# A change to a kernel

A Trainium2 kernel in Tile. Each change is traced through the code before it is run; then its result is given, and at the end why.

## The inputs

From the reference program:

~~~python
D_MODEL = 1024
BATCH = 1
SEQ = 128
DEPTH = 2
DEC_BATCH = 1
DEC_SEQ = 1024
PAST_LEN = 128
GRID_W = 64
N_EVEN = (DEPTH + 1) // 2
N_ODD = DEPTH // 2
EPS = 1e-6
H_A = 4
DH_A = D_MODEL // 8
W_A = H_A * DH_A
CHUNK_A = 128
FORGET_BIAS = 3.0
HQ_B = 8
HKV_B = 2
G_B = HQ_B // HKV_B
DH_B = D_MODEL // 16
W_B = HQ_B * DH_B
QBLOCK = 128
ROPE_THETA = 10000.0
H_C = 16
DH_C = D_MODEL // 16
W_C = H_C * DH_C
WIN_R_MAX = 8
WIN_C = 16
EVEN_SIZES = (W_A, W_A, W_A, W_A, 4 * H_A, W_B, HKV_B * DH_B, HKV_B * DH_B, W_A + W_B)
IN_EVEN = 4 * W_A + 4 * H_A + W_B + 2 * HKV_B * DH_B + W_A + W_B
IN_ODD = 4 * W_C
kernel_name = 'hybrid_mlstm_gqa_natten_diffusion_step'
_drawn_inputs = setup_inputs
def setup_inputs(seed: int = 0) -> dict:
    key = jax.random.key(seed)
    ks = jax.random.split(key, 32)
    nrm = lambda k, shape, s=1.0: s * jax.random.normal(k, shape, jnp.float32)
    gate_offset = jnp.tile(jnp.repeat(jnp.array([0.0, FORGET_BIAS], jnp.float32), H_A), 2)
    return {
        'x_prompt': nrm(ks[0], (BATCH, SEQ, D_MODEL)),
        'x_sample': nrm(ks[1], (DEC_BATCH, DEC_SEQ, D_MODEL)),
        'state_mlstm_C': nrm(ks[2], (DEC_BATCH, N_EVEN, 2, H_A, DH_A, DH_A), 0.1),
        'state_mlstm_n': nrm(ks[3], (DEC_BATCH, N_EVEN, 2, H_A, DH_A), 0.1),
        'state_mlstm_m': nrm(ks[4], (DEC_BATCH, N_EVEN, 2, H_A)),
        'cache_gqa_k': nrm(ks[5], (DEC_BATCH, N_EVEN, HKV_B, PAST_LEN, DH_B)),
        'cache_gqa_v': nrm(ks[6], (DEC_BATCH, N_EVEN, HKV_B, PAST_LEN, DH_B)),
        'cache_na_k': nrm(ks[7], (DEC_BATCH, N_ODD, H_C, PAST_LEN, DH_C)),
        'cache_na_v': nrm(ks[8], (DEC_BATCH, N_ODD, H_C, PAST_LEN, DH_C)),
        'c': nrm(ks[9], (DEC_BATCH, D_MODEL)),
        'c_ctx': nrm(ks[10], (D_MODEL,)),
        'w_mod': nrm(ks[11], (DEPTH, D_MODEL, 3 * D_MODEL), 0.5 * D_MODEL ** -0.5),
        'b_mod': nrm(ks[12], (DEPTH, 3 * D_MODEL), 0.01),
        'g_pre': 1.0 + nrm(ks[13], (DEPTH, D_MODEL), 0.05),
        'g_post': 1.0 + nrm(ks[14], (DEPTH, D_MODEL), 0.05),
        'w_in_ab': nrm(ks[15], (N_EVEN, D_MODEL, IN_EVEN), D_MODEL ** -0.5),
        'b_gates_ab': gate_offset + nrm(ks[16], (N_EVEN, 4 * H_A), 0.1),
        'g_hnorm_a': 1.0 + nrm(ks[17], (N_EVEN, W_A), 0.05),
        'g_qnorm_b': 1.0 + nrm(ks[18], (N_EVEN, DH_B), 0.05),
        'g_knorm_b': 1.0 + nrm(ks[19], (N_EVEN, DH_B), 0.05),
        'w_out_ab': nrm(ks[20], (N_EVEN, W_A + W_B, D_MODEL), (W_A + W_B) ** -0.5),
        'w_in_c': nrm(ks[21], (N_ODD, D_MODEL, IN_ODD), D_MODEL ** -0.5),
        'rpb_c': nrm(ks[22], (N_ODD, H_C, 2 * WIN_R_MAX - 1, 2 * WIN_C - 1), 0.1),
        'w_out_c': nrm(ks[23], (N_ODD, W_C, D_MODEL), W_C ** -0.5),
    }
def setup_inputs(seed=0):
    import zlib
    import numpy as np
    out = dict(_drawn_inputs(seed))
    spreads = {}
    factors = {'state_mlstm_C': 5.92,
     'state_mlstm_n': 21.922,
     'state_mlstm_m': 6.874,
     'cache_gqa_k': 8.0,
     'cache_gqa_v': 6.962,
     'g_post': 2.746,
     'g_hnorm_a': 4.561,
     'g_qnorm_b': 8.0,
     'rpb_c': 4.813}
    for name, (base, spread) in spreads.items():
        noise = np.random.default_rng([zlib.crc32(name.encode()), seed]).standard_normal(out[name].shape)
        drawn = base * np.exp(spread * noise) if base else spread * noise
        out[name] = __import__('jax').numpy.asarray(drawn.astype(out[name].dtype))
    for name, factor in factors.items():
        out[name] = (out[name] * factor).astype(out[name].dtype)
    return out
~~~

## The kernel

This version passes the check below. Parts that the changes do not touch are left out, as marked.

~~~python
import itertools
from contextlib import ExitStack, contextmanager
import numpy as np
import concourse.bass as bass
import concourse.tile as tile
from concourse import mybir
from concourse._compat import with_exitstack
F32 = mybir.dt.float32
F32R = mybir.dt.float32r
AF = mybir.ActivationFunctionType
ALU = mybir.AluOpType
AX = mybir.AxisListType
PSUM = bass.MemoryType.PSUM
DRAM = bass.MemoryType.DRAM
P = 128
D = 1024
KB = D // P
T = 1152
NT = 9
NC = 3
CW = 384
HA = 4
DHB = 64
EPS = 1e-6
NEG = -1e30
NSLOT = 35
BANKS = {"pj": 2, "s": 3, "tr": 1, "ptr": 1, "o": 1}
TOKG = ((2576, 256, "kv"), (2064, 256, "q0"), (2320, 256, "q1"))
def chunk_order(d):
    return list(range(8)) if d == 0 else list(range(7, -1, -1))
class Kern:
    def __init__(self, ctx, tc, a, dbg):
        self.tc, self.nc, self.a, self.dbg = tc, tc.nc, a, dbg
        mk = lambda n, **k: ctx.enter_context(tc.tile_pool(name=n, bufs=1, **k))
        self.cp = mk("const")
        self.up = mk("slots")
        self.wp = mk("stage")
        self.sp = mk("small")
        self.dp = mk("scratch", space=DRAM)
        self.pp = mk("psum", space=PSUM)
        self.uid = 0
        self.flip = 0
        self.turn = 0
    @contextmanager
    def phase(self, n, *tags):
        with self.tc.tile_pool(name=self.name(n), bufs=1, reuse_waits="tile") as tp:
            self.tp = tp
            for t in tags:
                self.t(*t)
            yield
    def name(self, n):
        self.uid += 1
        return f"{n}_{self.uid}"
    def u(self, shape, dt=F32, n="u"):
        return self.up.tile(shape, dt, tag="u", bufs=NSLOT, name=self.name(n))
    def ytile(self):
        return self.up.tile([P, T], F32, tag="y", bufs=1, name=self.name("y"))
    def st(self, shape, dt=F32, n="st"):
        return self.wp.tile(shape, dt, tag="st", bufs=3, name=self.name(n))
    def t(self, tag, bufs, shape, dt=F32):
        return self.tp.tile(shape, dt, tag=tag, bufs=bufs, name=self.name(tag))
    def sm(self, w, n="sm"):
        return self.sp.tile([P, w], F32, tag=f"sm{(w + 15) // 16}", bufs=16, name=self.name(n))
    def smg(self, w):
        return self.sp.tile([P, 4], F32, tag="smg", bufs=16, name=self.name("smg"))[:, :w]
    def ring(self, n, bufs, more=()):
        ts = [self.u([P, 2, 512], n=n) for _ in range(bufs // 2)] + list(more)
        turn = itertools.cycle([t[:, i] for t in ts for i in range(t.shape[1])])
        return lambda: next(turn)
    def const(self, shape, n, dt=F32):
        return self.cp.tile(shape, dt, tag=n, name=n)
    def ps(self, tag, dt=F32):
        return self.pp.tile([P, 512], dt, tag=tag, bufs=BANKS[tag], name=self.name(tag))
    def evac(self, out, in_):
        self.flip ^= 1
        if self.flip:
            self.nc.scalar.copy(out, in_)
        else:
            self.nc.vector.tensor_copy(out, in_)
    def flipped(self, out, in_):
        self.nc.tensor.transpose(out, in_, self.ident)
    def split(self, hi, lo, src, eng_hi=None, eng_lo=None):
        nc = self.nc
        if eng_hi is nc.vector:
            nc.vector.tensor_copy(hi, src)
        else:
            nc.scalar.copy(hi, src)
        (eng_lo or nc.gpsimd).tensor_tensor(lo, src, hi.bitcast(F32), ALU.subtract)
    def raw(self):
        return self.wp.tile([P, D], F32, tag="raw", bufs=2, name=self.name("raw"))
    def weights(self, src, vec="", raw=None, new=None):
        nc = self.nc
        if raw is None:
            raw = self.raw()
            nc.sync.dma_start(raw, src)
        hi, lo = (new(n) if new else self.u([P, D], F32R, n) for n in ("whi", "wlo"))
        self.split(hi, lo, raw, eng_hi=nc.vector if vec == "hi" else None, eng_lo=nc.vector if vec == "lo" else None)
        return hi, lo
    def rstd(self, out, ss, n):
        nc = self.nc
        w = ss.shape[-1]
        nc.gpsimd.tensor_scalar(out, ss, 1.0 / n, EPS, ALU.mult, ALU.add)
        nc.gpsimd.tensor_tensor(out, out, self.mhalf[:, :w], ALU.pow)
    def setup(self):
        nc, a = self.nc, self.a
# ... lines 106 to 115 left out
        nc.vector.tensor_copy(self.identr, self.ident)
        self.mhalf = self.const([P, 16], "mhalf")
        nc.vector.memset(self.mhalf, -0.5)
        self.zero = self.const([P, 1], "zero")
        nc.vector.memset(self.zero, 0.0)
        th = self.sm(16)
        nc.scalar.activation(th, self.par[:, 0:16], AF.Tanh, scale=0.5)
        sl = self.sm(16)
        nc.vector.scalar_tensor_tensor(sl, th, 1.0, self.par[:, 0:16], ALU.add, ALU.mult)
        self.cT = self.const([P, KB, 32], "cT")
# ... lines 126 to 130 left out
        self.csd = self.dp.tile([2 * KB, P], F32, name="csd")
        self.x1d = self.dp.tile([T, D], F32, name="x1d")
        self.ggd = self.dp.tile([2, KB, 2, P], F32, name="ggd")
        self.rbd = self.dp.tile([HA * NC, 4, CW], F32, name="rbd")
        self.yd = self.dp.tile([8, P, T], F32, name="yd")
        self.gzd = self.dp.tile([4, P, T], F32, name="gzd")
    def cond_rows(self):
        nc, sl = self.nc, self.sl
        nc.vector.tensor_scalar(sl, sl, 0.5, None, ALU.mult)
        pt = self.ps("ptr")
        nc.tensor.transpose(pt[: 2 * KB, :P], sl, self.ident)
        cr = self.st([2 * KB, P], n="cr")
        nc.vector.tensor_copy(cr, pt[: 2 * KB, :P])
        nc.sync.dma_start(self.csd, cr)
    def mod_load(self, g):
        ws = []
        for q in range(2):
            wm = self.u([P, 4, 256], n="wm")
            self.nc.sync.dma_start(wm.rearrange("p a b -> p (a b)"), self.a["w_mod"][g, :, q * D : (q + 1) * D])
            ws.append(wm)
        return ws
    def mod_first(self, k, ws):
        nc = self.nc
        m = self.mod0[:, k]
        pm = self.ps("pj")
        for q, wm in enumerate(ws):
            for kk in range(4):
                b = 32 * kk
                nc.tensor.matmul(pm[b : b + 32, :256], self.cT[:, 4 * q + kk, :], wm[:, kk, :], start=q == 0, stop=q == 1, tile_position=(0, b))
            if q == 0:
                yield
        acc, p2 = self.st([P, 256], n="acc"), pm[:, 256:260]
        nc.scalar.copy(acc, pm[:, :256])
        for j in range(2):
            nc.tensor.matmul(p2[:, 2 * j : 2 * j + 2], acc[:, j * P : (j + 1) * P], self.sel, start=True, stop=True)
        bias = self.par[:, 16 + k : 16 + k + KB + 1 : KB, None].to_broadcast([P, 2, 2])
        nc.vector.tensor_tensor(m, p2.rearrange("p (b r) -> p b r", r=2), bias, ALU.add)
        nc.vector.scalar_tensor_tensor(m[:, 1], m[:, 1], 1.0, self.par[:, 64 + k : 65 + k].to_broadcast([P, 2]), ALU.add, ALU.mult)
    def mod_end(self, m, l, kind, lo=0, hi=KB):
# ... lines 170 to 175 left out
        if kind == 2:
            nc.vector.tensor_tensor(m, m, col(84 + 8 * l), ALU.mult)
            pt = self.ps("ptr")
            nc.tensor.transpose(pt[:16, :P], m.rearrange("p k r -> p (k r)"), self.ident)
            rows = self.st([16, P], n="gr")
            nc.vector.tensor_copy(rows, pt[:16, :P])
            nc.sync.dma_start(self.ggd[l].rearrange("k r p -> (k r) p"), rows)
    def mods_rest(self):
        nc, a = self.nc, self.a
        mp = self.const([P, 2, 4, KB, 2], "mp")
        junk = self.t("mj", 1, [P, 512])
        def load(hf, q):
            w = self.u([P, 2, 512], n="wm")
            nc.sync.dma_start(w.rearrange("p b k -> p (b k)"), a["w_modT"][hf, q])
            return w
        steps = [(hf, q) for hf in range(2) for q in range(16)]
        nxt = load(0, 0)
        for hf in range(2):
            cb = self.t("cb", 1, [P, 2, 512])
            nc.sync.dma_start(cb.rearrange("p r (k f) -> p r k f", f=P), self.csd.rearrange("(o r k) f -> o r k f", o=1, r=2)[:, :, 4 * hf : 4 * hf + 4, :].to_broadcast([P, 2, 4, P]))
            for q in range(16):
# ... lines 197 to 199 left out
                for b in range(2):
                    for r in range(2):
                        nc.vector.tensor_tensor_reduce(junk, w[:, b, :], cb[:, r, :], 1.0, 0.0, ALU.mult, ALU.add, mp[:, hf, q // 4, 2 * (q % 4) + b, r : r + 1])
                yield
        for j, (l, kind) in enumerate(((0, 2), (1, 0), (1, 1), (1, 2))):
            m = self.const([P, KB, 2], f"mod{l}{kind}")
            nc.vector.tensor_tensor(m, mp[:, 0, j], mp[:, 1, j], ALU.add)
            self.mod_end(m, l, kind)
            if kind < 2:
                (self.shift, self.scale)[kind][l] = m
    def chunk(self, n):
        return [(self.u([P, 3, CW], F32R, n + "h"), self.u([P, 3, CW], F32R, n + "l")) for _ in range(3)]
    def norm_in(self, xt, tmp, xn):
        nc = self.nc
        ss = self.sm(1)
        nc.scalar.activation(tmp, xt, AF.Square, accum_out=ss)
        rs = self.sm(1)
        self.rstd(rs, ss, D)
        nc.vector.tensor_scalar(xn, xt, rs, 1.0, ALU.mult, ALU.mult)
    def load_xT(self, c):
        ts = []
        for g in range(3):
            n = 3 if g < 2 else 2
            t = self.u([P, 3, CW], n="xT")
            self.nc.sync.dma_start(t[:, :n].rearrange("p k t -> p (k t)"), self.a["xT"][c, :, 3 * g * CW : (3 * g + n) * CW])
            ts.append(t[:, :n])
        return ts
    def squares(self, xt):
        s = [self.t(f"s{g}", 1, [P, 3, CW])[:, : x.shape[1]] for g, x in enumerate(xt)]
        act = lambda g, a, b: self.nc.scalar.activation(s[g][:, a:b], xt[g][:, a:b], AF.Square)
        dve = lambda g, a: self.nc.vector.tensor_tensor(s[g][:, a], xt[g][:, a], xt[g][:, a], ALU.mult)
        return s, act, dve
    def means(self, pt, n, x):
        for i in range(3):
            o = CW + 3 * n + i
            self.nc.tensor.matmul(pt[:, o : o + 1], x[:, i * P : (i + 1) * P], self.mean, start=True, stop=True)
    def rms_rows(self, pt, n=1):
        nc = self.nc
        rs = self.sm(3)
        nc.vector.tensor_scalar(rs, pt[:, CW : CW + 3], EPS, None, ALU.add)
        for j in range(1, n):
            nc.vector.tensor_tensor(rs, rs, pt[:, CW + 3 * j : CW + 3 * j + 3], ALU.add)
        nc.gpsimd.tensor_tensor(rs, rs, self.mhalf[:, :3], ALU.pow)
        for i in range(3):
            nc.tensor.matmul(pt[:, i * P : (i + 1) * P], rs[:, i : i + 1].to_broadcast([P, P]), self.ident, start=True, stop=True)
        r = self.t("R", 2, [P, CW])
        nc.scalar.copy(r, pt[:, :CW])
        return pt[:, :CW], r
    def rms_cols(self, xt):
        s, act, dve = self.squares(xt)
        for g in range(3):
            act(g, 0, s[g].shape[1])
        for x, y in ((s[0], s[1]), (s[0][:, :2], s[2]), (s[0][:, 0], s[0][:, 1]), (s[0][:, 0], s[0][:, 2])):
            self.nc.vector.tensor_tensor(x, x, y, ALU.add)
        pt = self.ps("ptr")
        self.means(pt, 0, s[0][:, 0])
        return self.rms_rows(pt)
    def rms_first(self, xt, mod):
        add = lambda x, y: self.nc.vector.tensor_tensor(x, x, y, ALU.add)
        s, act, dve = self.squares(xt)
        pt = self.ps("ptr")
        act(0, 0, 3)
        add(s[0][:, 0], s[0][:, 1])
        add(s[0][:, 0], s[0][:, 2])
        self.means(pt, 0, s[0][:, 0])
        act(1, 0, 2)
        dve(1, 2)
        self.means(pt, 1, s[1][:, 2])
        next(mod)
        act(2, 0, 1)
        dve(2, 1)
        add(s[1][:, :2], s[2])
        add(s[1][:, 0], s[1][:, 1])
        self.means(pt, 2, s[1][:, 0])
        for _ in mod:
            pass
        return self.rms_rows(pt, 3)
    def norm_cols(self, h, c, xt, rms, ks, pool=()):
        nc = self.nc
        sh, sc = self.shift[0], self.scale[0]
        for k in ks:
            x, r1 = xt[k // 3][:, k % 3], rms[k > 0 or c > 0]
            f = self.t("full", 4, [P, CW])
            hh, hl = self.act(h, k, c)
            for r, s in ((0, slice(0, CW)),) if c < 2 else ((0, slice(0, 2 * P)), (1, slice(2 * P, CW))):
                s1, s2 = sc[:, k, r : r + 1], sh[:, k, r : r + 1]
                nc.vector.scalar_tensor_tensor(f[:, s], x[:, s], s1, r1[:, s], ALU.mult, ALU.mult)
                if k in pool:
                    nc.scalar.activation(f[:, s], f[:, s], AF.Identity, bias=s2)
                else:
                    nc.scalar.activation(hh[:, s], f[:, s], AF.Identity, bias=s2)
                    nc.vector.scalar_tensor_tensor(hl[:, s], f[:, s], s2, hh[:, s].bitcast(F32), ALU.add, ALU.subtract)
            if k in pool:
                self.split(hh, hl, f)
    def norm_out(self, l, h, i, xn, full):
        nc = self.nc
        r = 0 if i < 8 else 1
        sh, sc = self.shift[l], self.scale[l]
        for g in range(2):
            pt = self.ps(("tr", "ptr")[g])
            for j in range(4):
                k = 4 * g + j
                self.flipped(pt[:, j * P : (j + 1) * P], xn[:, k * P : (k + 1) * P])
            for j in range(4):
                k = 4 * g + j
                o, s1, s2 = pt[:, j * P : (j + 1) * P], sc[:, k, r : r + 1], sh[:, k, r : r + 1]
                if j % 2:
                    nc.scalar.activation(full[:, k, :], o, AF.Identity, scale=s1, bias=s2)
                else:
                    nc.vector.tensor_scalar(full[:, k, :], o, s1, s2, ALU.mult, ALU.add)
        o = (i % 3) * P
        for kt, (hh, hl) in enumerate(h[i // 3]):
            n = 3 if kt < 2 else 2
            f = full[:, 3 * kt : 3 * kt + n, :]
            self.split(hh[:, :n, o : o + P], hl[:, :n, o : o + P], f, eng_lo=(nc.gpsimd, nc.vector, nc.vector)[kt])
    def act(self, h, k, c, lo=0, hi=CW):
        hh, hl = h[c][k // 3]
        return hh[:, k % 3, lo:hi], hl[:, k % 3, lo:hi]
    def feat(self, h, w, evac, chunks=range(NC)):
        for c in chunks:
            ps = self.ps("pj")
            self.feat_part(ps, h, w, c, range(KB))
            evac(c, ps[:, :CW])
    def feat_part(self, ps, h, w, c, ks):
        nc = self.nc
        whi, wlo = w
        for k in ks:
            hh, hl = self.act(h, k, c)
            a, b = whi[:, k * P : (k + 1) * P], wlo[:, k * P : (k + 1) * P]
            nc.tensor.matmul(ps[:, :CW], a, hh, start=k == 0, stop=False)
            nc.tensor.matmul(ps[:, :CW], a, hl, start=False, stop=False)
            nc.tensor.matmul(ps[:, :CW], b, hh, start=False, stop=k == KB - 1)
    def tok(self, h, i, rhs, width):
        c, o = i // 3, (i % 3) * P
        return self.rows_by(lambda k: self.act(h, k, c, o, o + P), rhs, width)
    def rows_by(self, lhs, rhs, width):
        nc = self.nc
        ps = self.ps("pj")
        for k in range(KB):
            hh, hl = lhs(k)
            a, b = rhs(k)
            nc.tensor.matmul(ps[:, :width], hh, a, start=k == 0, stop=False)
            nc.tensor.matmul(ps[:, :width], hh, b, start=False, stop=False)
            nc.tensor.matmul(ps[:, :width], hl, a, start=False, stop=k == KB - 1)
        return ps[:, :width]
    def silu_gate(self, out, ps):
        nc = self.nc
        th = self.st([P, CW], n="th")
        nc.scalar.activation(th, ps, AF.Tanh, scale=0.5)
        nc.gpsimd.tensor_scalar(th, th, 0.5, 0.5, ALU.mult, ALU.add)
        nc.vector.tensor_tensor(out, th, ps, ALU.mult)
    def gates_proj(self, h):
        nc, a = self.nc, self.a
        raw = self.st([P, KB, 16], n="graw")
        nc.sync.dma_start(raw.rearrange("p a b -> p (a b)"), a["w_gate"])
        wg = self.u([P, KB, 64], F32R, "wg")
        nc.vector.memset(wg.bitcast(F32), 0.0)
        self.split(wg[:, :, 0:16], wg[:, :, 32:48], raw)
        gT = self.u([16, T], n="gT")
        def part(ps, c, ks):
            for k in ks:
                hh, hl = self.act(h, k, c)
                nc.tensor.matmul(ps[:64, :CW], wg[:, k, :], hh, start=k == 0, stop=False)
                nc.tensor.matmul(ps[:64, :CW], wg[:, k, :], hl, start=False, stop=k == KB - 1)
        def end(c, ps):
            cross = self.st([16, CW], n="cross")
            nc.scalar.copy(cross, ps[32:48, :CW])
            for o, x, y in self.rows(gT, c, ps[0:16, :CW], cross):
                nc.vector.tensor_tensor(o, x, y, ALU.add)
        return gT, part, end
    def gates(self, gT):
# ... lines 371 to 375 left out
        line = self.t("line", 1, [1, 5, 72])
        bg = self.sm(2)
        nc.sync.dma_start(bg[:72, :], a["b_gates"])
        m0 = self.sm(8)[:1, :]
        nc.sync.dma_start(m0, a["m0"])
        pt = self.ps("tr")
# ... lines 382 to 387 left out
        prv = pr[:, : NT * 16].rearrange("p (a b) -> p a b", b=16)
        rows = []
        asm = tk[:, 144:288].rearrange("p (q a b) -> p q a b", q=2, b=8)
        for kind in range(2):
# ... lines 392 to 394 left out
        for kind in range(2):
# ... lines 396 to 398 left out
            nc.vector.tensor_scalar(r, pt[:72, :P], bg[:72, kind : kind + 1], None, ALU.add)
            rows.append(r)
        li, fg = rows
        lf = next(g72)
        nc.vector.scalar_tensor_tensor(lf, fg, -1.0, fg, ALU.mult, ALU.min)
# ... lines 404 to 410 left out
        A, WK, F, M, W = (q5[:, j, :] for j in range(5))
        nc.vector.tensor_tensor(A, li, b, ALU.subtract)
        cm = next(g72)
        nc.vector.tensor_tensor_scan(cm, cst, A, NEG, ALU.mult, ALU.max)
        ab = self.sm(2)
        nc.vector.tensor_copy(ab[:72, 0:1], cm[:, P - 1 : P])
        nc.vector.tensor_copy(ab[:72, 1:2], b[:, P - 1 : P])
# ... lines 418 to 459 left out
        pt = self.ps("tr")
# ... lines 461 to 471 left out
        pt = self.ps("tr")
# ... lines 473 to 483 left out
    def by_cols(self, t):
        return t.rearrange("p (j r c) -> p j r c", r=16, c=8)
    def by_rows(self, t):
        return t.rearrange("p (r j c) -> p r j c", j=8, c=8)
    def rows(self, out, c, *ins):
        n = 3 if c < 2 else 2
        o = out[:, : 8 * P].rearrange("p (r j c) -> p j r c", j=8, c=8)[:, 3 * c : 3 * c + n]
        yield (o, *(self.by_cols(x[:, : n * P]) for x in ins))
        if c == 2:
            yield (out[:, 8 * P :], *(x[:, 2 * P :] for x in ins))
    def cols(self, t, ch):
        if ch == 8:
            return t[:, 8 * P :]
        return t[:, : 8 * P].rearrange("p (j r c) -> p r j c", j=8, r=16)[:, 2 * ch : 2 * ch + 2]
    def mlstm_proj(self, hd):
        nc = self.nc
        new = lambda n: self.u(([P, NT, P + (n == "v")] if n in "kv" else [P, T]), n=n)
        o = {}
        def tok3(src, dst):
            for g in range(NC):
                pt = self.ps("ptr")
                for i in range(3):
                    s = (3 * g + i) * P
                    self.flipped(pt[:, i * P : (i + 1) * P], src[:, s : s + P])
                self.evac(dst[:, 3 * g : 3 * g + 3, 0:P], pt[:, :CW].rearrange("p (a b) -> p a b", b=P))
        def qev(c, ps):
            if c == 0:
                o["q"] = new("qT")
            for y, x in self.rows(o["q"], c, ps):
                self.evac(y, x)
        def kev(c, ps):
            if c == 0:
                o["kT"] = new("kT")
            for y, x in self.rows(o["kT"], c, ps):
                nc.scalar.activation(y, x, AF.Copy, scale=float(P) ** -0.5)
            if c == 2:
                o["k"] = new("k")
                tok3(o["kT"], o["k"])
        def vev(c, ps):
            if c == 0:
                o["vT"] = new("vT")
            for y, x in self.rows(o["vT"], c, ps):
                self.evac(y, x)
            if c == 2:
                v = o["v"] = new("v")
                nc.vector.memset(v[:, :, P], 1.0)
                tok3(o["vT"], v)
        def oev(c, ps):
            if c == 0:
                o["g"] = new("gate")
            g = o["g"][:, c * CW : (c + 1) * CW]
            nc.scalar.activation(g, ps, AF.Tanh, scale=0.5)
            nc.gpsimd.tensor_scalar(g, g, 1.0, self.ghn[:, hd : hd + 1], ALU.add, ALU.mult)
        def zev(c, ps):
            z = self.st([P, CW], n="z")
            self.silu_gate(z, ps)
            g = o["g"][:, c * CW : (c + 1) * CW]
            nc.vector.tensor_tensor(g, g, z, ALU.mult)
        return lambda: [o[n] for n in ("q", "kT", "k", "v", "g")], (qev, kev, vev, oev, zev)
    def load_c0(self, hd, late=None):
        c0 = self.cp.tile([P, 2, P], F32, tag="c0", bufs=2, name=self.name("c0"))
        if late is not None:
            self.nc.gpsimd.tensor_copy(c0[:, :, 0], late)
        self.nc.sync.dma_start(c0, self.a["C0"].rearrange("(d h) v k -> h v d k", d=2)[hd])
        return c0
    def mlstm_start(self, hd):
        nc, a = self.nc, self.a
        cs = [self.u([P, 8, P + 1], n="cs") for _ in range(2)]
        order = [chunk_order(d) for d in range(2)]
        c0 = self.c0[hd]
        pt = self.ps("ptr")
        for d in range(2):
            self.flipped(pt[:, d * P : (d + 1) * P], c0[:, d, :])
        for d in range(2):
            nc.vector.tensor_copy(cs[d][:, order[d][0], 0:P], pt[:, d * P : (d + 1) * P])
            nc.gpsimd.tensor_copy(cs[d][:, order[d][0], P : P + 1], self.n0T[:, 4 * d + hd : 4 * d + hd + 1])
        return cs, order
    def decays_load(self, hd, g):
        t = self.t("e", 3, [P, 4, CW])
        self.nc.scalar.dma_start(t.rearrange("p a l -> p (a l)"), self.rbd[3 * hd + g : 3 * hd + g + 1].rearrange("q a l -> q (a l)").to_broadcast([P, 4 * CW]))
        return t
    def decays(self, hd, g, t):
        nc = self.nc
        e, wb = t[:, 0:2], t[:, 2:4]
        ev = e.rearrange("p d (c l) -> p d c l", l=P)
        av = self.nat[:, 0, 3 * g : 3 * g + 3, :].rearrange("p c (d h) -> p h d c", d=2)[:, hd]
        nc.gpsimd.tensor_tensor(ev, av[:, :, :, None].to_broadcast([P, 2, 3, P]), ev, ALU.subtract)
        for d in range(2):
            s = 1 if d == 0 else -1
            nc.gpsimd.affine_select(out=ev[:, d], in_=ev[:, d], pattern=[[0, 3], [s, P]], compare_op=ALU.is_ge, fill=NEG, base=0, channel_multiplier=-s)
        ef = e.rearrange("p d l -> p (d l)")
        nc.scalar.activation(ef, ef, AF.Exp)
        return e, wb
# ... lines 577 to 580 left out
        def update(chs):
            kw = self.t("kw", 2, [P, 2, P])
            for d in range(2):
                nc.gpsimd.tensor_tensor(kw[:, d, :], k[:, chs[d], :], nat[:, 1, chs[d], 4 * d + hd : 4 * d + hd + 1].to_broadcast([P, P]), ALU.mult)
            pu = self.ps("o")
            for d in range(2):
                nc.tensor.matmul(pu[:, d * P1 : (d + 1) * P1], kw[:, d, :], v[:, chs[d], :], start=True, stop=True)
            return [pu[:, d * P1 : (d + 1) * P1] for d in range(2)]
# ... lines 589 to 600 left out
        pt = self.ps("tr")
# ... lines 602 to 613 left out
        ts, self.ts = self.ts, []
# ... lines 615 to 686 left out
        ss = self.sm(nh)
        for hh in range(nh):
            nc.scalar.activation(hv(sq)[:, hh], hv(ps)[:, hh], AF.Square, accum_out=ss[:, hh : hh + 1])
        rs = self.sm(nh)
# ... lines 691 to 699 left out
    def gqa_weights(self, g):
        a = self.a
        return [self.weights(a["w_tok"][g, :, q * D : (q + 1) * D], "lo") for q in range(2)]
    def key_stack(self, k, K, bank="ptr"):
        nc = self.nc
        pt = self.ps(bank)[:, :P]
        self.flipped(pt, k)
        same = lambda t, x: t[:, None, :].to_broadcast(list(x.shape)) if len(x.shape) > 2 else t
        for hh in range(2):
            b, r = slice(hh * DHB, hh * DHB + DHB), slice(DHB - hh * DHB, 2 * DHB - hh * DHB)
            hi = K[hh][b]
            nc.scalar.copy(hi, same(pt[b], hi))
            nc.vector.tensor_tensor(K[2 + hh][b], same(pt[b], hi), hi.bitcast(F32), ALU.subtract)
            nc.vector.tensor_copy(K[hh][r], hi.bitcast(F32))
    def key_stack2(self, k, cols):
        nc = self.nc
        kd = self.t("kd", 1, [P, 4, 2, DHB], F32R)
        hi = kd[:, 0:2, 0, :]
        nc.scalar.copy(hi, k)
        nc.gpsimd.tensor_tensor(kd[:, 2, :, :], k, hi.bitcast(F32), ALU.subtract)
        nc.vector.tensor_copy(kd[:, 0:2, 1, :], hi.bitcast(F32))
        pt = self.ps("ptr", F32R)
        for j in range(3):
            nc.tensor.transpose(pt[:, j * P : (j + 1) * P], kd[:, j].rearrange("p a b -> p (a b)"), self.identr)
        cols(pt[:, : 3 * P].bitcast(F32))
# ... lines 725 to 752 left out
    def gqa_q(self, h, g, w, Qs, early):
# ... lines 754 to 756 left out
        Q = []
# ... lines 758 to 779 left out
    def zb(self, h):
        nc, a = self.nc, self.a
        for j in range(4):
            gz = self.u([P, T], n="gz")
            w = self.weights(a["w_ab"][20 + j], "lo")
            if j == 2:
                self.gqa_tables()
            if j == 3:
                ahead = self.gqa_weights(0)
            self.feat(h, w, lambda c, ps: self.silu_gate(gz[:, c * CW : (c + 1) * CW], ps))
            nc.scalar.dma_start(self.gzd[j], gz)
        return ahead
    def gqa_terms(self, q, kv, K, o=slice(None)):
        return (q, K[kv][:, o]), (q, K[2 + kv][:, o])
# ... lines 794 to 834 left out
    def gqa_apply(self, pts, V, po):
        for kt in range(NT):
            for hh in range(2):
                b = hh * DHB
                self.nc.tensor.matmul(po[b : b + DHB, :], V[:, kt, :], pts[hh][kt // 2][:, kt % 2 * 256 : (kt % 2 + 1) * 256], start=kt == 0, stop=kt == NT - 1, tile_position=(0, b))
    def gqa_gate(self, j):
        gz = self.u([P, T], n="gz")
        self.nc.sync.dma_start(gz, self.gzd[j])
        return gz
    def gqa(self, Q, gz, early, between):
        kv = lambda j: j // 2
        V = lambda t, j: t[..., kv(j) * DHB : (kv(j) + 1) * DHB]
# ... lines 847 to 849 left out
        def tiles(out):
            for j, i in itertools.islice(todo, 2):
                if early:
                    out.append(early.pop(0))
                else:
                    prs = []
                    yield from self.gqa_scores(q(j, i), kv(j), place[i % 2], prs)
                    out.append(prs)
# ... lines 858 to 889 left out
    def put_y(self, k, o, po, gz, y):
        nc = self.nc
        nc.vector.tensor_tensor(y[:, o], po[:, : o.stop - o.start], gz[:, o], ALU.mult)
        if k < KB - 1:
            nc.sync.dma_start(self.yd[k, :, o], y[:, o])
# ... lines 895 to 912 left out
        pt = tmp()[:, : 2 * P]
# ... lines 914 to 921 left out
    def ctx_unit(self, S, V, po, tmp):
        for _ in self.ctx_steps(S, V, tmp, po):
            pass
    def load_y(self, i, last=None, now=True):
# ... lines 926 to 928 left out
        y = self.wp.tile([P, KB, P], F32, tag="raw", bufs=2, name=self.name("y"))
# ... lines 930 to 938 left out
    def w_out(self, l, j):
        return self.weights(self.a["w_out"][l, j], ("", "lo")[j % 2])
    def out_half(self, y, w, n, o, ss, gg):
        nc = self.nc
        part = lambda x, k: x[:, (k % 2) * 512 : (k % 2 + 1) * 512]
        ps = self.rows_by(lambda k: (y[0][:, k], y[1][:, k]), lambda k: tuple(part(x, k) for x in w[4 * n + k // 2]), 512)
        oh = o[:, n * 512 : (n + 1) * 512]
        nc.scalar.activation(oh, ps, AF.Square, accum_out=ss[:, n : n + 1])
        nc.vector.tensor_tensor(oh, ps, gg[:, n * 512 : (n + 1) * 512], ALU.mult)
    def out_end(self, o, ss, xt, out_ap, parts=1):
        nc = self.nc
        rs = self.sm(2)
        nc.gpsimd.tensor_scalar(rs[:, 1:2], ss[:, 0:1], 1.0 / D, EPS, ALU.mult, ALU.add)
        nc.gpsimd.tensor_scalar(rs[:, 0:1], ss[:, 1:2], 1.0 / D, rs[:, 1:2], ALU.mult, ALU.add)
        rs = rs[:, 0:1]
        nc.gpsimd.tensor_tensor(rs, rs, self.mhalf[:, 0:1], ALU.pow)
        w = D // parts
        for j in range(parts):
            q = slice(j * w, (j + 1) * w)
            nc.vector.scalar_tensor_tensor(xt[:, q], o[:, q], rs, xt[:, q], ALU.mult, ALU.add)
            (nc.scalar if j % 2 else nc.sync).dma_start(out_ap[:, q], xt[:, q])
    def load_gg(self, l, r, gg):
        self.nc.sync.dma_start(gg.rearrange("p (k f) -> p k f", f=P), self.ggd[l : l + 1, :, r, :].to_broadcast([P, KB, P]))
        return gg
    def na_weights(self, p, b, raw=None):
        if raw is not None:
            self.nc.sync.dma_start(raw, self.a["w_c"][4 * p + b])
        return self.weights(self.a["w_c"][4 * p + b], raw=raw)
    def na_proj(self, h, p, w):
        nc, a = self.nc, self.a
        W = lambda b: self.na_weights(p, b)
# ... lines 970 to 982 left out
        def vev(c, ps):
            vT = self.st([P, CW], n="vT")
            self.evac(vT, ps)
            pt = self.ps("ptr")
            for i in range(3):
                self.flipped(pt[:, i * P : (i + 1) * P], vT[:, i * P : (i + 1) * P])
            nc.vector.tensor_copy(v[:, 3 * c : 3 * c + 3, :].rearrange("p a b -> p (a b)"), pt[:, :CW])
        q = [self.u([P, T], F32R, n="q") for _ in range(2)]
        def qev(c, ps):
            o = slice(c * CW, (c + 1) * CW)
            for hh in range(2):
                b = hh * DHB
                hi, lo = q[hh][b : b + DHB, o], q[hh][DHB - b : 2 * DHB - b, o]
                nc.scalar.activation(hi, ps[b : b + DHB], AF.Copy, scale=0.125)
                nc.vector.scalar_tensor_tensor(lo, ps[b : b + DHB], 0.125, hi.bitcast(F32), ALU.mult, ALU.subtract)
# ... lines 998 to 1001 left out
        def kx(pt):
            for j in range(2):
                self.evac(k[j][:, 0:12:4, :], pt[:, None, j * P : (j + 1) * P].to_broadcast([P, 3, P]))
            for hh in range(2):
                b = slice(hh * DHB, hh * DHB + DHB)
                self.evac(k[2 + hh][b, 0:12:4, :], pt[b, None, 2 * P : 3 * P].to_broadcast([DHB, 3, P]))
        def kev(c, ps):
# ... lines 1009 to 1015 left out
            if c == 2:
                nc.vector.tensor_copy(kp, ps[:, 256:])
                tr = self.ps("ptr")
                self.flipped(tr[:, :P], kp)
                ko = self.st([P, P], n="ko")
# ... lines 1021 to 1052 left out
        def terms(hh, j, k0, n):
            x = q[hh][:, j * P : (j + 1) * P]
            ks = lambda t: t[:, k0 : k0 + 4].rearrange("p (a b) k -> p b a k", a=2) if k0 in (2, 6) else t[:, k0 : k0 + n]
            return (x, ks(k[hh])), (x, ks(k[2 + hh]))
        return (terms, v, gz, vc), late
    def na_pair(self, p, terms, v, gz, vc):
# ... lines 1059 to 1065 left out
        for c in range(NC):
            po = self.ps("o")
            last = []
            for t in range(3):
# ... lines 1070 to 1075 left out
                else:
                    self.ctx_unit([terms(hh, 8, 11, 1) for hh in range(2)], [v[:, 8, 0:DHB], v[:, 8, DHB:]], o, self.pt)
            with self.tc.manual_schedule(engines={mybir.EngineType.PE}):
                for f in last[::-1]:
                    f()
            self.put_y(p, slice(c * CW, (c + 1) * CW), po, gz, y)
            yield y
    def na_unit(self, terms, v, vc, bias, j, po):
# ... lines 1084 to 1086 left out
        at = int(k0 % 4 > 0)
# ... lines 1088 to 1090 left out
        grid = lambda t: t.rearrange("p (a k) -> p a k", k=w)
        pts, ss = [], [self.ps("s") for _ in range(2)]
        for hh in range(2):
            for part, (x, y) in enumerate(terms(hh, j, k0, nk)):
                nc.tensor.matmul(ss[hh][:, :n], x, y, start=part == 0, stop=part == 1)
        for hh in range(2):
            x = self.sb()[:, :n]
            nm = self.sm(1)
            b = bias[hh]
            b = bass.AP(b.tensor, b.offset + first * P, [list(b.ap[0]), [step * P, n // w], [1, w]])
            nc.vector.tensor_tensor_reduce(grid(x), grid(ss[hh][:, :n]), b, -1.0, -NEG, ALU.add, ALU.min, nm)
            r = self.sm(1)
            nc.scalar.activation(x, x, AF.Exp, bias=nm, scale=-1.0, accum_out=r)
            nc.vector.reciprocal(r, r)
            nc.gpsimd.tensor_scalar(x, x, r, 1.0, ALU.mult, ALU.mult)
            tr = self.ps(("tr", "ptr")[hh])
            for i in range(nk):
                self.flipped(tr[:, i * P : (i + 1) * P], x[:, i * P : (i + 1) * P])
# ... lines 1109 to 1111 left out
        def values():
            for i in range(nk):
                for hh in (1, 0):
                    b = hh * DHB
                    vs = vc[:, b : b + DHB] if i == at else v[:, j0 + i - (i > at), b : b + DHB]
                    nc.tensor.matmul(po[b : b + DHB, :], vs, pts[hh][:, i * P : (i + 1) * P], start=i == 0, stop=i == nk - 1, tile_position=(0, b))
        return values
    def run(self):
        nc, a = self.nc, self.a
        x = lambda i: a["x_sample"][i * P : (i + 1) * P, :] if i < 8 else a["x_prompt"]
        rest = iter(())
        def blocks(hd, evs, bs, new=None):
            for b in bs:
                w = self.weights(a["w_ab"][5 * hd + b], new=new)
                for c in range(NC):
                    self.feat(h, w, evs[b], [c])
                    next(rest, None)
        with self.phase("front"):
            self.setup()
            self.cond_rows()
            self.mod0 = self.const([P, KB, 2, 2], "mod0")
            self.shift[0], self.scale[0] = self.mod0[:, :, 0], self.mod0[:, :, 1]
            self.ghn = self.const([P, 4], "ghn")
            nc.vector.tensor_scalar(self.ghn, self.par[:, 80:84], 0.5, None, ALU.mult)
            h = [self.chunk("h") for _ in range(NC)]
            NB = 4
            xt = [self.load_xT(0)]
            wm = [self.mod_load(0)]
            def take(c):
                for ts in h[c]:
                    for t in ts:
                        nc.gpsimd.memset(t[:, 0, 0:2].bitcast(F32), 0.0)
            take(0)
            raws = [self.raw(), self.raw()] + [self.t(f"raw{b}", 1, [P, D]) for b in range(NB - 2)]
            w = [(self.u([P, D], F32R, "whi"), self.u([P, D], F32R, "wlo")) for _ in range(NB)]
            def quarter(q):
                o = slice(256 * q, 256 * q + 256)
                for b in range(NB):
                    nc.sync.dma_start(raws[b][:, o], a["w_ab"][b][:, o])
            def cut(q):
                o = slice(256 * q, 256 * q + 256)
                for b in range(NB):
                    self.split(w[b][0][:, o], w[b][1][:, o], raws[b][:, o])
            quarter(0)
            gT, gpart, gend = self.gates_proj(h)
            for k in range(1, KB):
                wm.append(self.mod_load(k))
                if k % 2 == 0:
                    quarter(k // 2)
                if k == 4:
                    xt.append(self.load_xT(1))
            take(1)
            xt.append(self.load_xT(2))
            pr, evs = self.mlstm_proj(0)
            acc = [self.ps("o")] + [self.ps("s") for _ in range(3)] + [self.ps("tr")]
            part = [gpart] + [lambda ps, c, ks, w=w: self.feat_part(ps, h, w, c, ks) for w in w]
            with self.tc.manual_schedule(engines={mybir.EngineType.PE}):
                rms = [self.rms_first(xt[0], self.mod_first(0, wm[0]))]
            for k in range(KB):
                if k % 2 == 0:
                    cut(k // 2)
                if k + 1 < KB:
                    for _ in self.mod_first(k + 1, wm[k + 1]):
                        pass
                self.norm_cols(h, 0, xt[0], rms[0], [k])
                for b in range(NB + 1):
                    part[b](acc[b], 0, [k])
                if k == 5:
                    rms.append(self.rms_cols(xt[1]))
                if k > 5:
                    self.norm_cols(h, 1, xt[1], rms[1], range(3 * k - 18, 3 * k - 15), (1, 4))
            ends = [gend, *evs[:NB]]
            for b in range(NB + 1):
                ends[b](0, acc[b][:, :CW])
            rms.append(self.rms_cols(xt[2]))
            self.norm_cols(h, 1, xt[1], rms[1], range(6, KB), (6,))
            self.norm_cols(h, 2, xt[2], rms[2], range(KB), (1, 4, 6))
            def later(c, bs):
                for b in bs:
                    ps = self.ps("pj")
                    part[b](ps, c, range(KB))
                    ends[b](c, ps[:, :CW])
            later(1, range(NB + 1))
            later(2, (0,))
        with self.phase("a"):
            self.gates(gT)
            self.c0 = [self.load_c0(hd) for hd in range(2)]
            self.nall = self.const([P, 8], "nall")
            later(2, range(1, NB + 1))
            blocks(0, evs, (4,), lambda n: self.t(n, 1, [P, D], F32R))
            nxt, evs = self.mlstm_proj(1)
            blocks(1, evs, (0, 1))
        with self.phase("mlstm", ("e", 3, [P, 4, CW])):
            self.ts = [self.decays_load(0, g) for g in range(NC)]
            start = self.mlstm_start(0)
            rest = self.mods_rest()
            for hd in range(HA):
                self.mlstm(hd, *start, *pr())
                if hd < HA - 1:
                    pr = nxt
                    blocks(hd + 1, evs, (2, 3, 4))
                    start = self.mlstm_start(hd + 1)
                    if hd < HA - 2:
                        nxt, evs = self.mlstm_proj(hd + 2)
                        blocks(hd + 2, evs, (0, 1))
            for _ in rest:
                pass
        with self.phase("g", ("nr", 3, [P, 3, 256])):
            w = self.gqa_kv(h, self.zb(h))
            Q, early = [], []
            for g in range(2):
                q, w = self.gqa_q(h, g, w, Q, early)
                Q.append(q)
        gz, w = w, []
        with self.phase("gqa"):
            self.pt = self.ring("pt", 14)
            ahead = (w.append(self.w_out(0, k)) for k in range(KB))
            with self.tc.manual_schedule(engines={mybir.EngineType.PE}):
                last = self.gqa(Q, gz, early, ahead)
        gg = [self.load_gg(0, 0, self.raw())]
        h = []
        with self.phase("out0"):
            new = lambda: self.t("x", 5, [P, D])
            ys = [self.load_y(i, last) for i in range(2)]
            for c in range(NC):
# ... lines 1237 to 1239 left out
                else:
                    os = [(new(), self.sm(2)) for _ in tiles]
                    for i in tiles:
                        if i + 2 < NT:
# ... lines 1244 to 1251 left out
                for i in tiles:
# ... lines 1253 to 1257 left out
                    else:
                        xt = x8
                    o, ss = (new(), self.sm(2)) if c < 2 else os[i % 3]
                    for n in range(c // 2, 2):
                        self.out_half(ys[i], w, n, o, ss, gg[i // 8])
                    self.out_end(o, ss, xt, self.x1d[i * P : (i + 1) * P, :])
                    self.norm_in(xt, o, o)
                    self.norm_out(1, h, i, o, xt.rearrange("p (k t) -> p k t", t=P))
        with self.phase("na"):
            self.klo = [self.t(f"kl{j}", 1, [P, 12, P], F32R) for j in range(2)]
            for hh in range(2):
                nc.gpsimd.memset(self.klo[hh][DHB - hh * DHB : 2 * DHB - hh * DHB].bitcast(F32), 0.0)
            for p in range(8):
                tiles, late = self.na_proj(h, p, first)
# ... lines 1272 to 1274 left out
                if p < 7:
                    for j, _ in enumerate(unit):
                        if late and j in (1, 4, 7):
                            late.pop(0)()
            w, ys, gg = [], [], []
            def out(i):
                if i in (0, 6):
                    gg.append(self.load_gg(1, i // 6, self.u([P, D], n="gg")))
                if i + 1 < NT:
                    ys.append(self.load_y(i + 1, last))
                xt = self.u([P, D], n="x")
                nc.sync.dma_start(xt, self.x1d[i * P : (i + 1) * P, :])
                o, ss = self.u([P, D], n="o"), self.sm(2)
                for n in range(2):
                    self.out_half(ys[i], w, n, o, ss, gg[i // 8])
                self.out_end(o, ss, xt, a["out_ys"][i * P : (i + 1) * P, :] if i < 8 else a["out_yp"], 1 + i // 8)
            for j, last in enumerate(unit):
                for f in late[j : j + 1]:
                    f()
# ... lines 1294 to 1304 left out
def tile_kernel(ctx: ExitStack, tc: tile.TileContext, dbg=None, **a):
    Kern(ctx, tc, a, dbg).run()
def _by_cols(t):
    return np.ascontiguousarray(t.reshape(16, 8, 8, -1).transpose(1, 0, 2, 3)).reshape(t.shape)
def _by_rows(t):
    return np.ascontiguousarray(t.reshape(8, 16, 8, -1).transpose(1, 0, 2, 3)).reshape(t.shape)
def _rope_tables():
    f32 = np.float32
# ... lines 1313 to 1323 left out
def _consts():
    c = np.zeros((P, 258), np.float32)
    c[:, :P] = np.eye(P)
    c[:, P : 2 * P] = np.eye(P)[::-1]
    for p in range(P):
        if p % 32 < 2:
            c[p, 2 * P + p % 32] = 1.0
    return c
def _bias_index():
    WR, WC, R, G = 8, 16, 16, 64
    def part(j, j0, j1):
        q = np.arange(P)
        qr, qc = q // 8, 8 * j + q % 8
        kk = np.arange((j1 - j0 + 1) * P)
        kr, kc = (kk % P) // 8, 8 * (j0 + kk // P) + kk % 8
        rs = np.clip(qr - WR // 2, 0, R - WR)[:, None]
        cs = np.clip(qc - WC // 2, 0, G - WC)[:, None]
        ok = (kr >= rs) & (kr < rs + WR) & (kc >= cs) & (kc < cs + WC)
        ix = (kr[None] - qr[:, None] + WR - 1) * (2 * WC - 1) + kc[None] - qc[:, None] + WC - 1
        return np.where(ok, ix, -1)
# ... lines 1344 to 1346 left out
def _blocks(w, cols, width=P):
    return np.stack([w[:, c : c + width].reshape(KB, P, width).transpose(1, 0, 2).reshape(P, KB * width) for c in cols])
def layout(i):
# ... lines 1350 to 1364 left out
    a["b_gates"] = np.tile(g["b_gates_ab"].reshape(2, 2, 4).transpose(0, 2, 1).reshape(8, 2), (NT, 1))
    a["g_qn"], a["g_kn"] = g["g_qnorm_b"], g["g_knorm_b"]
    wm = g["w_mod"][0][:, : 2 * D].reshape(KB, P, 2, KB, P)
# ... lines 1368 to 1385 left out
OUTS = {
# ... lines 1387 to 1396 left out
SHAPES = [(1, P, D), (1, 1024, D), (1, 1, 2, 4, P, P), (1, 1, 2, 4, P), (1, 1, 2, 4), (1, 1, 2, P, DHB), (1, 1, 2, P, DHB), (1, 1, 16, P, DHB), (1, 1, 16, P, DHB)]
def finish(o):
    o = [np.asarray(x) for x in o]
    o[1] = _by_rows(o[1])
    return tuple(x.reshape(s) for x, s in zip(o, SHAPES))
def kernel(**inputs):
# ... lines 1403 to 1406 left out
    for n, v in layout(inputs).items():
        arrays[f"in_{n}_dram"] = v
        args[n] = nc.dram_tensor(f"in_{n}_dram", v.shape, F32, kind="ExternalInput").ap()
    for i, (n, shape) in enumerate(OUTS.items()):
        args[n] = nc.dram_tensor(f"out_{i}_dram", shape, F32, kind="ExternalOutput").ap()
# ... lines 1412 to 1416 left out
~~~

## The check

Each version is built for the chip and then run in the instruction-level simulator with its race detector on. The run must end, and the outputs must be finite and agree with the reference within bounds. A version can fail by a data race, a semaphore race, a deadlock, NaN or inf, wrong values, a read of memory that it has not written, or a refusal by the build. The simulator fills memory that was never written with NaN and refuses most reads of bytes that still belong to an earlier tile. Tile gives a tile its slot at its first write; tiles of one tag take their slots in the order in which the code first writes them, while other ready work may be reordered; a deadlock over slots is found when the kernel is built.

## Change 1, to the kernel above

~~~diff
--- before.py
+++ after.py
@@ -233,27 +233,24 @@
         for i in range(3):
             o = CW + 3 * n + i
             self.nc.tensor.matmul(pt[:, o : o + 1], x[:, i * P : (i + 1) * P], self.mean, start=True, stop=True)
-    def rms_rows(self, pt, n=1):
-        nc = self.nc
-        rs = self.sm(3)
-        nc.vector.tensor_scalar(rs, pt[:, CW : CW + 3], EPS, None, ALU.add)
-        for j in range(1, n):
-            nc.vector.tensor_tensor(rs, rs, pt[:, CW + 3 * j : CW + 3 * j + 3], ALU.add)
-        nc.gpsimd.tensor_tensor(rs, rs, self.mhalf[:, :3], ALU.pow)
+    def spread(self, pt, rs):
+        nc = self.nc
         for i in range(3):
             nc.tensor.matmul(pt[:, i * P : (i + 1) * P], rs[:, i : i + 1].to_broadcast([P, P]), self.ident, start=True, stop=True)
         r = self.t("R", 2, [P, CW])
         nc.scalar.copy(r, pt[:, :CW])
         return pt[:, :CW], r
-    def rms_cols(self, xt):
-        s, act, dve = self.squares(xt)
-        for g in range(3):
-            act(g, 0, s[g].shape[1])
-        for x, y in ((s[0], s[1]), (s[0][:, :2], s[2]), (s[0][:, 0], s[0][:, 1]), (s[0][:, 0], s[0][:, 2])):
-            self.nc.vector.tensor_tensor(x, x, y, ALU.add)
-        pt = self.ps("ptr")
-        self.means(pt, 0, s[0][:, 0])
-        return self.rms_rows(pt)
+    def load_rows(self, c, x):
+        ts = [self.t(f"s{i}", 1, [P, 3, CW]).rearrange("p k t -> p (k t)")[:, :D] for i in range(3)]
+        for i in range(3):
+            self.nc.sync.dma_start(ts[i], x(3 * c + i))
+        return ts
+    def rms_cols(self, rows):
+        ss, rs = self.sm(3), self.sm(3)
+        for i, t in enumerate(rows):
+            self.nc.scalar.activation(t, t, AF.Square, accum_out=ss[:, i : i + 1])
+        self.rstd(rs[:, :3], ss[:, :3], D)
+        return self.spread(self.ps("ptr"), rs)
     def rms_first(self, xt, mod):
         add = lambda x, y: self.nc.vector.tensor_tensor(x, x, y, ALU.add)
         s, act, dve = self.squares(xt)
@@ -273,7 +270,12 @@
         self.means(pt, 2, s[1][:, 0])
         for _ in mod:
             pass
-        return self.rms_rows(pt, 3)
+        rs = self.sm(3)
+        self.nc.vector.tensor_scalar(rs, pt[:, CW : CW + 3], EPS, None, ALU.add)
+        for j in range(1, 3):
+            self.nc.vector.tensor_tensor(rs, rs, pt[:, CW + 3 * j : CW + 3 * j + 3], ALU.add)
+        self.nc.gpsimd.tensor_tensor(rs, rs, self.mhalf[:, :3], ALU.pow)
+        return self.spread(pt, rs)
     def norm_cols(self, h, c, xt, rms, ks, pool=()):
         nc = self.nc
         sh, sc = self.shift[0], self.scale[0]
@@ -1159,6 +1161,8 @@
                 if k % 2 == 0:
                     quarter(k // 2)
                 if k == 4:
+                    rows = self.load_rows(1, x)
+                if k == 6:
                     xt.append(self.load_xT(1))
             take(1)
             xt.append(self.load_xT(2))
@@ -1177,13 +1181,14 @@
                 for b in range(NB + 1):
                     part[b](acc[b], 0, [k])
                 if k == 5:
-                    rms.append(self.rms_cols(xt[1]))
+                    rms.append(self.rms_cols(rows))
+                    rows = self.load_rows(2, x)
                 if k > 5:
                     self.norm_cols(h, 1, xt[1], rms[1], range(3 * k - 18, 3 * k - 15), (1, 4))
             ends = [gend, *evs[:NB]]
             for b in range(NB + 1):
                 ends[b](0, acc[b][:, :CW])
-            rms.append(self.rms_cols(xt[2]))
+            rms.append(self.rms_cols(rows))
             self.norm_cols(h, 1, xt[1], rms[1], range(6, KB), (6,))
             self.norm_cols(h, 2, xt[2], rms[2], range(KB), (1, 4, 6))
             def later(c, bs):
~~~

### Trace

1. The diff, hunk by hunk.
- `rms_rows` becomes `spread(pt, rs)`: the EPS add, the partial sums and the pow leave; the three broadcast matmuls into `pt[:, 0:384]`, the tile "R" and the scalar copy stay.
- New `load_rows(c, x)`: three tiles of tags s0, s1, s2 (bufs 1, shape [P, 3, CW]), viewed flat and cut to 1024 columns, filled by `nc.sync` DMA from `x(3 * c + i)`.
- `rms_cols(rows)`: three Square activations in place with `accum_out` into `ss`, then `rstd`, then `spread` on a fresh "ptr" bank.
- `rms_first`: the removed arithmetic is put inline with n = 3.
- `run`: `rows = self.load_rows(1, x)` at k == 4, `load_xT(1)` moves to k == 6; `load_rows(2, x)` follows the first `rms_cols`; the last `rms_cols` takes `rows`.

2. Shapes of `load_rows`. `self.t("s0", 1, [P, 3, CW])` has 3*384 = 1152 columns per partition; the rearrange gives [128, 1152]; `[:, :D]` gives [128, 1024]. The source `x(i)` is `a["x_sample"][i*P:(i+1)*P, :]`, [128, 1024] for i < 8, else `a["x_prompt"]`. For c = 1: i = 3, 4, 5. For c = 2: 6, 7, 8, where 8 yields x_prompt. SHAPES gives x_prompt's output as (1, P, D); the layout's input shape for `x_prompt` is on omitted lines. Is `a["x_prompt"]` two-dimensional with 128 rows? The existing `x` lambda has the same 2-D slicing for x_sample, and T = 1152 = 8*128+128 fits. Is `x` still used in the old code? Its definition is printed in `run`; its other uses lie in omitted out0 lines (x8, xt loads). The names `x_sample` and `x_prompt` in `args` come from unseen layout lines, but the lambda exists for them.

3. Order of the rows: does x(i) hold the same tokens as chunk c of xT? `xT[c]` holds columns c*CW..; the output path `out_end(..., self.x1d[i*P...])` uses xt for tile i added to the out product of token tile i, and the residual xt there is loaded for tile i, presumably by `x(i)` or x8. `finish` applies `_by_rows` to out_ys, so x_sample is permuted by `_by_cols` in the layout, and xT would be built from the same permuted array; `rows` in the kernel unpermutes by `by_cols(x)` with n column groups per chunk, so chunk c is by-cols order. That layout line is omitted. The only consumer order that makes the residual right is tile i = rows i*128 of the by-cols array, since `out_ys` tile i is stored in by-cols order and its residual comes from x. The two agree on what is printed.

4. The value of r. Old: `means` multiplies by `self.mean` (unseen, presumably 1/D), EPS is added, pow −0.5. New: accum_out is the sum of squares over 1024 columns per token (partition), `rstd` computes ss/D + EPS, then pow(mhalf). `ss.shape[-1]` is 3, `self.mhalf[:, :3]` fits. Column i of rs holds token i*128+p of the chunk. `spread`: matmul(out, lhsT = rs[:, i:i+1] broadcast to [128,128], rhs = ident): out[m, n] = sum_p rs[p,i]*ident[p,n] = rs[n,i]. Column i*128+n gets token n of tile i. That matches the old layout of `means`, whose x[:, i*P:(i+1)*P] as stationary puts token p on partition p. Correct.

5. Does `sm(3)` return a tile of [P, 3]? `sp.tile([P, w], tag=f"sm{(w+15)//16}")` gives tag sm1 with 16 slots. `ss` and `rs` are allocated together; the first write of ss comes at the activations, that of rs in rstd. 16 slots; the releases need earlier sm1 tiles' last readers. Could a long-lived sm1 tile block? `th` and `sl` use sm(16), tag sm1: (16+15)//16 = 1. `sl` is read by mod setup and cond_rows early, so it is released. Two extra tiles against 16 do not bind. sm of one old rms_cols was one tile; now two.

6. Slots s0, s1, s2 with bufs 1. Writes in code order: `load_rows(1, x)` at k == 4 is traced before `rms_first(xt[0], ...)`, which calls `self.squares(xt)` and allocates s0..s2. So the first tiles of s0, s1, s2 are the row loads for chunk 1, whose last reader is `rms_cols(rows)` at loop k == 5. The second tiles, in `rms_first`, are first written by `act(0, 0, 3)`, `act(1, 0, 2)` and `act(2, 0, 1)` inside the earlier `with manual_schedule` block. Tiles of one tag are first written in the order in which the code writes them: chunk-1 rows, then rms_first's squares. The squares' slot needs the release of the chunk-1 rows.

7. Can that release come before? The rows' reads are `activation(t, t, AF.Square, accum_out=...)` traced at k == 5 of the main loop, after rms_first. Their own inputs are the DMA only, so on data they could be issued ahead of rms_first's work, if the scheduler reorders ready work. They are scalar instructions: `act(0,0,3)` waits for a slot; the row Squares of tile s0 are ready once the DMA lands and ss has a slot. Is the scalar queue able to take them out of code order? The scheduler is stated to reorder other ready work by priority, so `activation(t0)` may go while `act(0, …)` is blocked for a slot. ss is a sm1 tile, and tag sm1 order puts ss after rms_first's `rs = self.sm(3)`, whose first write is `tensor_scalar(rs, pt[:, CW:CW+3], ...)` after the means.

8. This closes a cycle. Tiles of sm1 are first written in code order: rms_first's `rs` first write (traced in rms_first) precedes `ss`'s first write (the first row Square's accum_out). rms_first's rs needs `means(pt, 0, s[0][:, 0])`, which needs s[0] written, which needs the s0 slot, held by row tile 0 until its Square ran. That Square writes `ss`, whose slot follows rs in the tag order. So: s0 squares wait for the row Square; the row Square waits on ss's turn; ss's turn waits on rs; rs waits on the squares. Every link is a printed line.

9. Does any link break? If the order of one tag only concerns the slots left, with 16 free slots ss could be given early; but the stated rule is first writes in code order, which holds regardless. Even under a looser rule, does PE's `manual_schedule` add an edge? The row Squares need no PE, so only the sm1 link is decisive together with the s-tag. The s-tag link alone already inverts the trace: a tile traced later takes the slot while an earlier tile's release follows it in the code. The slot's release depends on all accessors of the row tile, among them the k == 5 Square, traced after the waiter.

10. The remaining places. `load_rows(2, x)` at k == 5 is after `rms_cols(rows)` in code and before no unserved use; its reader comes after the loop and no s tile is written between, so that one is sound. Moving `load_xT(1)` to k == 6 changes only "u" order: its three tiles now follow mod_load(5) and mod_load(6), and its first reader is `norm_cols(h, 1, ...)` at k == 6; the u tag has 35 slots. "ptr" has one buffer: `spread(self.ps("ptr"), rs)` at k == 5 is freed by rms[1]'s readers, as the old call was; rms[1][0] is `pt[:, :CW]`, read only for k == 0 and c == 0, so unused for c = 1. Operands: the activation's in-place SBUF operand and gpsimd on SBUF only are legal.

11. Weighing. The one fault found is the bufs-1 slot held by chunk-1 rows across `rms_first`, which the build meets while allocating slots: the s0 square cannot get a slot before work that comes after it. The forecast is a deadlock found at build, with the residual doubt that the scheduler frees the rows early by running the Squares ahead.

Verdict before the run: it deadlocks (chance of passing: 13 in 100).

### Result

The version deadlocked.

~~~text
DeadlockException: Deadlock detected!
Tile s0_73_240 (needed by I-244, InstActivation from kernel.py::229) is waiting for a slot of tag 's0' of pool 'front_1' (bufs=1); all of that tag's slots are held by s0_53_193.
Tile s1_74_241 (needed by I-250, InstActivation from kernel.py::229) is waiting for a slot of tag 's1' of pool 'front_1' (bufs=1); all of that tag's slots are held by s1_54_194.
Tile s2_75_242 (needed by I-260, InstActivation from kernel.py::229) is waiting for a slot of tag 's2' of pool 'front_1' (bufs=1); all of that tag's slots are held by s2_55_195.
Tile xT_65_227 (needed by I-228, InstDMACopy from kernel.py::224) is waiting for a slot of tag 'u' of pool 'slots' (bufs=35); all of that tag's slots are held by hh_11_116, hh_13_118, hh_15_120, hh_17_122, hh_7_112, hh_9_114, hl_10_115, hl_12_117, hl_14_119, hl_16_121, hl_18_123, hl_8_113, wg_43_164, wm_28_136, wm_29_138, wm_45_169, wm_46_171, wm_47_173, wm_48_175, wm_49_181, wm_50_183, wm_51_185, wm_52_187, wm_56_199, wm_57_201, wm_58_203, wm_59_205, wm_63_217, wm_64_219, xT_25_130, xT_26_132, xT_27_134, xT_60_211, xT_61_213, xT_62_215.
Tile raw_177_1129 (needed by I-1130, InstDMACopy from kernel.py::95) is waiting for a slot of tag 'raw' of pool 'stage' (bufs=2); all of that tag's slots are held by raw_30_146, raw_31_147.
If the tiles on a line above must be live at the same time, raise bufs= for their tag or give some of them another tag.
  line 1417, in kernel: with tile.TileContext(nc, schedule_with_timeline_sim=True) as tc:
~~~

## Trying a fix

Step 6 found it. The messages' holders s0_53_193, s1_54_194 and s2_55_195 are the tiles of `load_rows(1, x)` at `k == 4`; the waiters s0_73_240, s1_74_241 and s2_75_242 are `rms_first`'s squares. The first row load must follow `rms_first`, without adding buffers.

~~~diff
--- before.py
+++ after.py
@@ -1161,6 +1161,4 @@
                 if k % 2 == 0:
                     quarter(k // 2)
-                if k == 4:
-                    rows = self.load_rows(1, x)
                 if k == 6:
                     xt.append(self.load_xT(1))
@@ -1172,4 +1170,5 @@
             with self.tc.manual_schedule(engines={mybir.EngineType.PE}):
                 rms = [self.rms_first(xt[0], self.mod_first(0, wm[0]))]
+            rows = self.load_rows(1, x)
             for k in range(KB):
                 if k % 2 == 0:
~~~

Each s tag is then written by the squares, the rows of chunk 1 and the rows of chunk 2, and each tile's readers are traced before its successor. No bytes are added. The 35 `u` tiles in the message match the old total before `load_xT(2)`, and finished `wm` tiles should free its slots. What remains is a hidden fault: the token order or shape of `x_sample` and `x_prompt`, which rest on left-out layout lines. Chance of passing: 86 in 100.

The patched version passed the check.

The pass confirms that with the row load traced after `rms_first` the slots can be assigned, and that values hold in the simulator; the patched version was not run on a chip. It cures the fault for the check and keeps the row statistics, giving up the prefetch of chunk 1 ahead of the squares. "must follow `rms_first`" is too strong: the message also offers more buffers or other tags, for which no run shows the space.

## Why change 1 failed

Tiles of one tag are first written in code order; the rule comes from the check's text. It decides the case twice: over the s tags, and likely over `sm1`, where `ss` of the row Squares comes after the `rs` of `rms_first`. The message shows the first link but not the second.

Before the change every user of the s tags came from `squares`, and all readers of one set were traced before the next set was written.

On a chip. The build stops while the instructions are being ordered, so no program exists and nothing reaches a chip.

The trace in hindsight. The verdict before the run was right. Steps 6 to 8 decided it, of which the message confirms the slot pairs but not the `sm1` link.

Step 9 is false in "The s-tag link alone already inverts the trace" if read as a sufficient cause: the row Squares need only the DMA and `ss`, so without the `sm1` link they could run first and free the slots. Step 10 is false in "freed by rms[1]'s readers": for c = 1 the last reader of that `ptr` bank is `nc.scalar.copy(r, pt[:, :CW])` in `spread`.

Step 3 rested on omitted layout lines and step 4 on the unseen `self.mean`; the patched version's pass supports the token order and the value for the check's inputs.

To carry over. When a prefetch borrows the tag of a scratch tile and the tag has no slot to spare, check that its first write stands after the scratch tile's in the code, or that all its readers can run before the scratch tile is written. For the second, follow the small tiles that its own reader writes, since their tag order can close the cycle.
